# A change to a kernel

A Trainium2 kernel in raw Bass. Each change is traced through the code before it is run; then its result is given, and at the end why.

## The inputs

From the reference program:

~~~python
D_MODEL = 1024
BATCH = 1
SEQ = 256
DEPTH = 2
GRID_W = 64
CTX_LEN = 256
N_MIXERS = 2
MIXER_ATTN = 0
MIXER_POOL = 1
N_HEADS = 8
HEAD_DIM = 64
V_DIM = 2 * HEAD_DIM
QK_WIDTH = N_HEADS * 2 * HEAD_DIM
V_WIDTH = N_HEADS * V_DIM
ROPE_BASE = 10000.0
ROPE_PAIRS_PER_AXIS = HEAD_DIM // 4
POOL_WINDOWS = (2, 4, 8, 16)
N_POOL_GROUPS = len(POOL_WINDOWS)
POOL_GROUP = D_MODEL // N_POOL_GROUPS
D_FF = -(-8 * D_MODEL // (3 * 256)) * 256
Q_BLOCK = 128
ALPHA = (2.0 * DEPTH) ** 0.25
BETA = (8.0 * DEPTH) ** -0.25
LN_EPS = 1e-5
N_MOD = 6
N_ATTN_LAYERS = (DEPTH + 1) // 2
N_POOL_LAYERS = DEPTH // 2
DEPTH_2 = 1
NORM_EPS = 1e-6
REL_BUCKETS = 32
REL_MAX_DIST = 2048
A_HEADS = 8
A_IDX_HEADS = 4
A_IDX_DIM = 64
A_TOPK_MAX = 256
B_HEADS = 8
B_KV_HEADS = 2
B_GROUP = B_HEADS // B_KV_HEADS
B_CMP_LEN = 32
B_CMP_STRIDE = 16
B_SEL_LEN = 64
B_SEL_TOPK_MAX = 16
B_WINDOW = 512
B_Q_BLOCK = 64
C_GROUPS = ((128, 1), (512, 4), (2048, 16))
C_HEADS_PER_GROUP = 4
C_PAD = 2048
def setup_inputs(seed=0):
    out = dict(first_inputs(seed))
    for name, value in second_inputs(seed + 1).items():
        if name != "x":
            out[name + "_2"] = value
    return out
def setup_inputs(seed=0):
    import zlib
    import numpy as np
    out = dict(_drawn_inputs(seed))
    spreads = {}
    factors = {'b_mod': 4.26,
     'attn_lambda': 8.0,
     'attn_subln_g': 22.889,
     'pool_scale': 20.444,
     'qk_norm_g_2': 3.462}
    for name, (base, spread) in spreads.items():
        noise = np.random.default_rng([zlib.crc32(name.encode()), seed]).standard_normal(out[name].shape)
        drawn = base * np.exp(spread * noise) if base else spread * noise
        out[name] = jnp.asarray(drawn.astype(out[name].dtype))
    for name, factor in factors.items():
        out[name] = (out[name] * factor).astype(out[name].dtype)
    return out
~~~

## The kernel

This version passes the check below. Parts that the changes do not touch are left out, as marked.

~~~python
from contextlib import ExitStack
import numpy as np
import concourse.bass as bass
from concourse import mybir
F32 = mybir.dt.float32
F32R = mybir.dt.float32r
ALU = mybir.AluOpType
ACT = mybir.ActivationFunctionType
AX = mybir.AxisListType.X
P = 128
SEQ = 256
TT = SEQ // P
D = 1024
KC = D // P
NB = 512
# ... lines 16 to 23 left out
D_FF = -(-8 * D // (3 * 256)) * 256
# ... lines 25 to 42 left out
REL_HEADS = 28
SROW = 384
# ... lines 45 to 58 left out
MODS = 2
# ... lines 60 to 66 left out
def shape_constants():
# ... lines 68 to 82 left out
    d = SEQ - 1 - np.arange(SROW)
# ... lines 84 to 90 left out
    rowmask = np.zeros((REL_HEADS, SROW), np.float32)
# ... lines 92 to 105 left out
def w_panels(a):
    out = []
    def add(key, w, kg, chunks, lo, hi, at=None):
# ... lines 109 to 112 left out
        for nb in range(FNB):
# ... lines 114 to 124 left out
    for nb, kg in QKV_ORDER:
        add(("qkv", nb, kg), a["attn_w_qkv"][0], kg, PK, nb * NB, nb * NB + NB)
    for kg in range(2):
        for nb in range(2):
# ... lines 129 to 133 left out
    for nb, (lo, hi) in enumerate(Z_BLOCKS[:Z_BESIDE]):
# ... lines 135 to 140 left out
    for kind, nb, br, kg in DENSE:
# ... lines 142 to 144 left out
        elif kind == "mix":
            lo = MIX + br * D + nb * NB
# ... lines 147 to 150 left out
        for nb in range(2):
# ... lines 152 to 154 left out
def build(nc, a, out, scratch):
    panels = w_panels(a)
    panel_at = {key: i for i, (key, *_) in enumerate(panels)}
    with ExitStack() as ctx:
        def sb(name, cols, parts=P):
            return ctx.enter_context(nc.sbuf_tensor(name, [parts, cols], F32))
        def sem(name):
            return ctx.enter_context(nc.semaphore(name))
        def v3(ap, a_):
            return ap.rearrange("p (a b) -> p a b", a=a_)
# ... lines 165 to 168 left out
        ring = [sb(f"ring{i}", PK * NB) for i in range(RING)]
# ... lines 170 to 177 left out
        big = sb("big", 16384)
# ... lines 179 to 181 left out
        aux = sb("aux", 12288)
        x_tok = sb("x_tok", TT * D)[:].rearrange("p (t n) -> p t n", t=TT)
        y_tok = sb("y_tok", TT * D)[:].rearrange("p (t n) -> p t n", t=TT)
        table = sb("table", P + TT * 2 * HD + SEQ + TT * N_CMP)
        ident = table[:, 0:P]
        rope_cos = table[:, P:P + SEQ]
        causal = table[:, P + 4 * HD:P + 4 * HD + SEQ]
        cmp_mask = v3(table[:, P + 4 * HD + SEQ:], TT)
# ... lines 190 to 195 stand in the diff
        cs = sb("cs", 46)
        modacc_raw = sb("modacc", MODS * NB)
        modacc = v3(modacc_raw[:], MODS)
        tmp = v3(sb("tmp", 2 * NB)[:], 2)
        small = sb("small", 368)
        ln_cols = v3(sb("ln_cols", 8 * KC)[:], 8)
        rms_z, rms_half = small[:, 16:18], small[:, 18:20]
# ... lines 203 to 209 stand in the diff
        kT = v3(big[:, 2048:6144], HEADS)
        v_tok = v3(big[:, 6144:10240], 4)
        swap, rope_sin = big[:, 11776:11904], big[:, 11904:12160]
# ... lines 213 to 231 left out
        bias = v3(aux[:, 0:REL_HEADS * SEQ], REL_HEADS)
# ... lines 233 to 241 left out
        pT = [aux[:, 7680 + NB * i:7680 + NB * i + NB] for i in range(3)] + \
             [modacc_raw[:, NB:2 * NB], y_flat[:, SLOT:SLOT + NB]]
        z_sq = v3(aux[:, 11264:12288], TT)
        rel = v3(aux[:, 10240:10240 + 4 * SEQ], 4)
        v_spread = modacc_raw[:, 0:NB].rearrange("p (g h n) -> p g h n", g=2, h=4)
# ... lines 247 to 250 left out
        xc = modacc_raw[:, 0:4 * 16 * N_CMP].rearrange("p (k l n) -> p k l n", k=4, l=16)
        cmp_k = srow[0:N_CMP, :]
        ckd = v3(cmp_k[:, 0:2 * P], 2)
        vcmp = v3(cmp_k[:, 2 * P:], 2)
        kcT = v3(sb("kcT", 2 * N_CMP)[:], 2)
        pcT = v3(table[:, P:P + 2 * P], 2)
        colsrc, possrc, oh_sb, rm_sb, rel_sb = (
            big[0:N_COLS, 0:P], big[0:32, 128:256], big[0:32, 256:640], big[0:REL_HEADS, 640:1024],
            big[0:32, 1024:1024 + REL_HEADS])
        lam_in = v3(big[:, 1100:1356], 4)
        lnsrc = big[0:8 * KC, 1356:1356 + P]
        banks_raw = ctx.enter_context(nc.psum_tensor("bank", [P, 8 * NB], F32))
# ... lines 263 to 279 left out
        srow_done, srow_stored, bias_landed = sem("srow_done"), sem("srow_stored"), sem("bias_landed")
# ... lines 281 to 316 left out
        POOLS = {"gemm": (0, 1, 2, 3, 4, 5), "misc": (6, 7), "z": (0, 1, 2, 3), "side": (4, 5, 6, 7), "unit": (0, 1, 4, 5, 6), "mix": (2, 3), "O2": (7,),
# ... lines 318 to 324 left out
        def result(eng, key):
            b, n = where[key]
            eng.wait_ge(filled[b], n)
            return psum[b]
        def empties(ins, key):
            ins.then_inc(emptied[where[key][0]], 1)
        def wait_emptied(eng, key):
            b, n = where[key]
            eng.wait_ge(emptied[b], n)
# ... lines 334 to 367 left out
        def splitter(one):
            nxt = [0]
            def split_to(i):
                while nxt[0] <= min(i, len(panels) - 1):
                    if nxt[0] in ordinal:
                        one(nxt[0])
# ... lines 374 to 383 left out
        FIRST = (0, 2, 1, 3)
        COMPS = (2, 3, 4, 9, 5, 6, 7, 8, 10, 11)
        N_FIRST, N_HALVES = 4, 2 * len(COMPS)
        turn_of = {comp: i for i, comp in enumerate(COMPS)}
# ... lines 388 to 393 left out
        def mod_half_panel(eng, m):
            if m < MODS:
                result(eng, ("modrow", N_FIRST - MODS + m))
            else:
                eng.wait_ge(mod_acc, m - MODS + 1)
            l, comp = divmod(COMPS[m // 2], 6)
# ... lines 400 to 405 stand in the diff
        HALF_AT.update({("ffn1", 1): 18, ("ffn1", 2): 19})
        COMP_AT = {("ffn0", 0): 9, ("ffn0", 3): 5, ("ffn0", 6): 6, ("ffn0", 9): 7, ("ffn1", 4): 11}
        N_SMALL_LOADS = len(small_loads)
# ... lines 409 to 483 left out
        def _(pe):
            released = [0]
            next_panel = [0]
            def take(key, pool="gemm"):
                b = POOLS[pool][turn[pool] % len(POOLS[pool])]
                turn[pool] += 1
                if uses[b]:
                    pe.wait_ge(emptied[b], uses[b])
                uses[b] += 1
                where[key] = (b, uses[b])
                return psum[b]
            def fills(ins, key):
                ins.then_inc(filled[where[key][0]], 1)
# ... lines 497 to 507 left out
            def mm(o, l, r, start, stop, **kw):
                return nc.tensor.matmul(o, l, r, start=start, stop=stop, **kw)
            def product(o, ls, rs_, start, stop, **kw):
                pairs = [(0, 0)] if len(ls) == 1 else [(0, 0), (0, 1), (1, 0)]
                for n, (x, y) in enumerate(pairs):
                    ins = mm(o, ls[x], rs_[y], start and n == 0, stop and n == len(pairs) - 1, **kw)
                return ins
            def sweeps(stage, key, chunks, inputs):
                for wx, hx in ((0, 0), (1, 0), (0, 1)):
                    if wx:
                        wait_lo(pe, panel_at[key])
                    for c in chunks:
# ... lines 520 to 522 left out
                        elif not wx:
# ... lines 524 to 533 left out
            def gemm(stage, lhs, tts, nb, width, groups, inputs=lambda c: (), pool="gemm"):
                banks = {tt: take((stage, nb, tt), pool) for tt in tts}
                last = groups[-1][1] - 1
                for kg, (lo, hi) in enumerate(groups):
                    w = panel((stage, nb, kg), nb > 0)
                    if nb == 0:
                        for c, wx, hx, first, final in sweeps(stage + "_h", (stage, nb, kg), range(lo, hi), inputs):
                            for tt in tts:
                                ins = mm(banks[tt][:, 0:width], lhs(tt, c)[hx], w[wx][:, c - lo, :],
                                         first and kg == 0, final and c == last)
                                if final and c == last:
                                    fills(ins, (stage, nb, tt))
                    else:
                        for tt in tts:
# ... lines 548 to 550 left out
                            if hi - 1 == last:
                                fills(ins, (stage, nb, tt))
                    release((stage, nb, kg), ins, (stage, nb, tts[-1]) if hi - 1 == last else None)
            def gemm_by_tile(stage, lhs, groups, inputs, sums={}, pool="gemm", early=None):
                last = groups[-1][1] - 1
                for kg, (lo, hi) in enumerate(groups):
                    final = hi - 1 == last
                    both = (stage, 1, kg) not in panel_at
                    for nb in range(2):
# ... lines 560 to 563 left out
                        if by_sweeps:
                            if kg == 0:
                                for tt in range(TT):
                                    take((stage, nb, tt), pool)
                            for c, wx, hx, head, end in sweeps("mixed", (stage, nb, kg), range(lo, hi), inputs):
                                for tt in range(TT):
                                    ins = mm(psum[where[(stage, nb, tt)][0]], lhs(tt, c)[hx], w[wx][:, c - lo, :],
                                             head and kg == 0, end and final)
                                    if end and final:
                                        fills(ins, (stage, nb, tt))
                        for tt in () if by_sweeps else range(TT):
                            if kg == 0:
                                take((stage, nb, tt), pool)
# ... lines 577 to 582 left out
                            if final:
                                fills(ins, (stage, nb, tt))
# ... lines 585 to 590 left out
            def keep_busy(pool, n):
# ... lines 592 to 594 left out
                for _ in range(n):
                    mm(psum[b][:, 0:P], ident, ident, True, True)
            def transposes(key, sources, pool="gemm"):
                bank = take(key, pool)
# ... lines 599 to 601 left out
                fills(ins, key)
            def mod_rows_first(n, pool):
                pe.wait_ge(mod_landed[n % MODS], 16 * (n // MODS + 1))
                bank = take(("modrow", n), pool)
                for j in range(KC):
                    q = 32 * (j % 4)
                    ins = mm(bank[q:q + 32, :], cs[:, 2 * j:2 * j + 32], modring[n % MODS][:, j, :], j < 4, j >= 4)
                fills(ins, ("modrow", n))
            def mod_columns_first(n, pool):
                wait_emptied(pe, ("modrow", n))
                bank = take(("modcol", n), pool)
                for s in range(4):
                    ins = mm(bank[:, 2 * s:2 * s + 2], modacc[:, n % MODS, s * P:(s + 1) * P], quarter2[:, :], True, True)
                fills(ins, ("modcol", n))
            def mod_sums(comp):
                pe.wait_ge(mod_acc, 2 * turn_of[comp] + 2)
                if mod_is_row(comp):
# ... lines 619 to 629 stand in the diff
                    for ch in range(KC):
                        if ch % PK == 0:
                            pe.wait_ge(xn_done if tt else xn_first, 2 * version + 1 + ch // PK)
                        key = turned(stage, ch)
                        if tt == 0 and ch % 2 == 0:
                            take(key, pools[ch // PK])
                        part = turned_part(psum[where[key][0]], ch)
                        ins = nc.tensor.transpose(part[:, tt * P:(tt + 1) * P], y_tok[:, tt, ch * P:(ch + 1) * P], ident)
                        if tt == TT - 1 and ch % 2:
                            fills(ins, key)
            def token_tile(x, c, tt):
                return [x_[:, c, tt * P:(tt + 1) * P] for x_ in x]
            def ffn(name):
                for nb in range(FNB):
                    banks = [take((name, "g", nb)), take((name, "u", nb))]
                    for kg in range(2):
# ... lines 646 to 651 left out
                        if nb == 0:
                            for c, wx, hx, head, end in sweeps(name + "_h", (name + "_in", nb, kg),
                                                               range(kg * PK, kg * PK + PK),
                                                               lambda c: (turned(name + "_h", c),)):
                                for half in range(2):
                                    for s in range(2):
                                        lo = half * 256 + s * P
                                        ins = mm(banks[half][:, s * 256:s * 256 + 256], w[wx][:, c - kg * PK, lo:lo + P],
                                                 hT[hx][:, c, :], head and kg == 0 and s == 0, end and kg == 1,
                                                 skip_group_check=True)
                                    if end and kg == 1:
                                        fills(ins, (name, "gu"[half], nb))
                        else:
                            for half in range(2):
                                for s in range(2):
                                    for c in range(PK):
                                        ins = block(half, s, c)
# ... lines 669 to 674 stand in the diff
                             lambda c: ((name, "u", c // 2),), {2: 8, 5: 10} if name == "ffn0" else {})
            pe.wait_ge(table_landed, 16)
            pe.wait_ge(cols_landed, 16 * N_SMALL_LOADS)
            transposes("cols", [colsrc], "pre")
            transposes("ln_cols", [lnsrc], "pre")
            transposes("pos", [possrc], "pre")
            fills(mm(take("srow", "pre")[0:REL_HEADS, 0:SROW], rel_sb, oh_sb, True, True), "srow")
# ... lines 682 to 695 left out
            def keys(hg, kg, j):
# ... lines 697 to 699 left out
                if kg == 0:
                    take(("K", h), "dense")
# ... lines 702 to 705 left out
                if kg == 1:
                    fills(ins, ("K", h))
                if j == 3:
                    release(key, ins, ("K", h) if kg == 1 else None)
            def queries(hg, kg, between=None):
                key = ("qkv", hg, kg)
                w = panel(key)
                for pr in range(2):
                    if kg == 0:
                        take(("Q", 2 * hg + pr), "out" if hg == 0 else "dense")
# ... lines 716 to 722 left out
                    if kg == 1:
                        fills(ins, ("Q", 2 * hg + pr))
# ... lines 725 to 727 left out
            def vals(hg, kg, tt):
# ... lines 729 to 731 left out
                if kg == 0:
                    take(("V", hg, tt), "dense")
# ... lines 734 to 737 left out
                if kg == 1:
                    fills(ins, ("V", hg, tt))
                if tt == 3:
                    release(key, ins, ("V", hg, tt) if kg == 1 else None)
            def swap_keys(pr):
# ... lines 743 to 745 left out
                fills(mm(v3(take(("swapK", pr), "misc"), 2), swap, kT[:, 2 * pr:2 * pr + 2, SEQ:], True, True), ("swapK", pr))
            def swap_queries(pr):
                wait_emptied(pe, ("Q", pr))
                fills(mm(v3(take(("swapQ", pr), "misc"), 2), swap, qT[:, 2 * pr:2 * pr + 2, :], True, True), ("swapQ", pr))
            def scores(u):
# ... lines 751 to 753 left out
                for m in range(2):
                    rows = slice(m * HD, (m + 1) * HD)
                    fills(mm(take(("S", u, m), "score"), qT[rows, h, qt * P:(qt + 1) * P], kT[rows, h, :],
                             True, True), ("S", u, m))
            def turn_probs(u):
                pe.wait_ge(probs_done, u + 1)
                transposes(("PT", u), [prob[u % 8][:, kb * P:(kb + 1) * P] for kb in range(4)], "misc")
            def values(u):
                hg, qt, j = UNITS0[u]
                h = 4 * hg + j
                if u % 4 == 0:
                    take(("O", u // 4), "out")
# ... lines 766 to 769 left out
                for kb in range(4):
                    ins = mm(o[:, j * P:(j + 1) * P], probs_turned(u)[:, kb * P:(kb + 1) * P],
                             v_tok[:, kb, h * P:(h + 1) * P], kb == 0, kb == 3)
                if u % 4 == 3:
                    fills(ins, ("O", u // 4))
            def late_columns():
                for n in (2, 3):
                    mod_columns_first(n, "misc")
            def early_keys():
                key = ("qkv", 2, 0)
                w = panel(key, False)
                for h in range(4):
                    take(("K", h), "dense")
                for x, y in ((0, 0), (1, 0), (0, 1)):
# ... lines 784 to 788 left out
                    for c in range(PK):
                        if y:
                            wait_emptied(pe, ("pre", c))
                        elif not x:
                            pe.wait_ge(h_hi, c + 1)
                        for h in range(4):
                            ins = mm(psum[where[("K", h)][0]], w[x][:, c, h * P:(h + 1) * P], hcT[y][:, c, :],
                                     (x, y, c) == (0, 0, 0), False)
                release(key, ins)
            def late_keys():
                key = ("qkv", 2, 1)
                w = panel(key)
                for c in range(PK):
                    pe.wait_ge(late_tokens, c + 1)
                    for h in range(4):
                        ins = product(psum[where[("K", h)][0]], [x[:, c, h * P:(h + 1) * P] for x in w],
                                      [x[:, PK + c, :] for x in hcT], False, c == PK - 1)
                        if c == PK - 1:
                            fills(ins, ("K", h))
                release(key, ins, ("K", 3))
            def first_keys_and_queries():
                keep_busy("dense", 4)
                early_keys()
                for n in (2, 3):
                    mod_rows_first(n, "misc")
# ... lines 814 to 818 left out
            def second_keys_and_queries():
                for i in range(8):
# ... lines 821 to 826 left out
                    elif i:
                        values(i - 2)
                        values(i - 1)
                    if i == 5:
                        mod_sums(3)
# ... lines 832 to 837 stand in the diff
                mod_sums(4)
            def values_and_scores(hg):
                vals(hg, 0, 0)
                swap_queries(2 * hg)
                swap_queries(2 * hg + 1)
                vals(hg, 0, 1)
                for u in (0, 2, 4):
                    scores(8 * hg + u)
# ... lines 846 to 851 stand in the diff
                    scores(8 * hg + u)
            def o_transposes(hg, pool):
                for g in (2 * hg, 2 * hg + 1):
                    pe.wait_ge(o_done, g + 1)
# ... lines 856 to 862 left out
            def wo_by_sweeps(kg, tts):
                key = ("wo", 0, kg)
                w = held["o", 0] = panel(key, False)
                for wx, hx in ((0, 0), (1, 0), (0, 1)):
                    if wx:
                        wait_lo(pe, panel_at[key])
                    for c in range(PK):
                        if hx:
                            wait_emptied(pe, ("oT", 2 * kg + c // 2))
                        elif not wx:
                            pe.wait_ge(h_hi, HIGHS_BEFORE["oT"] + 2 * kg + c // 2 + 1)
                        for tt in tts:
                            if kg == 0 and (wx, hx, c) == (0, 0, 0):
                                take(("wo", 0, tt), "dense")
                            ins = mm(psum[where[("wo", 0, tt)][0]], token_tile(hT, kg * PK + c, tt)[hx], w[wx][:, c, :],
                                     kg == 0 and (wx, hx, c) == (0, 0, 0), kg == 1 and (wx, hx, c) == (0, 1, PK - 1))
                            if kg == 1 and (wx, hx, c) == (0, 1, PK - 1):
                                fills(ins, ("wo", 0, tt))
                if len(tts) == TT:
                    release(key, ins, ("wo", 0, TT - 1) if kg == 1 else None)
            def wo(nb, kg, tt):
                if tt == 0:
                    held["o", nb] = panel(("wo", nb, kg))
                if kg == 0:
                    take(("wo", nb, tt), "dense")
# ... lines 888 to 891 left out
                if kg == 1:
                    fills(ins, ("wo", nb, tt))
# ... lines 894 to 912 left out
            o_transposes(1, "misc")
# ... lines 914 to 917 left out
            x_transposes_by_tile("ffn0_h", 0, ("out", "misc"), ("misc", 10))
            ffn("ffn0")
            keep_busy("misc", 4)
            pe.wait_ge(poolm_landed, 16)
            for kt in range(TT):
                for ch in range(KC):
                    if ch % PK == 0:
                        pe.wait_ge(xn_done if kt else xn_first, 3 + ch // PK)
                    if kt == 0:
                        take(("pl", ch), "gemm" if ch < len(POOLS["gemm"]) else "misc")
                    bank = psum[where[("pl", ch)][0]]
                    ins = mm(bank[:, 0:SEQ], y_tok[:, kt, ch * P:(ch + 1) * P],
                             pool_m[:, kt * 4 + ch // 2, :], kt == 0, kt == TT - 1)
                    if kt == TT - 1:
                        fills(ins, ("pl", ch))
            w, = panel(("pool", 0, 0))
            for nb in range(2):
                for tt in range(TT):
                    for ch in range(PK * nb, PK * nb + PK):
                        wait_emptied(pe, ("pl", ch))
                    bank = take(("poolw", nb, tt))
                    for g in (2 * nb, 2 * nb + 1):
                        for c in range(2):
                            ins = mm(bank[:, (g % 2) * 256:(g % 2) * 256 + 256],
                                     pooledT[:, 2 * g + c, tt * P:(tt + 1) * P], w[:, 2 * g + c, :],
                                     c == 0, c == 1)
                    fills(ins, ("poolw", nb, tt))
            release(("pool", 0, 0), ins, ("poolw", 1, TT - 1))
            x_transposes_by_tile("ffn1_h", 2, ("gemm", "misc"), ("misc", 12))
            turn["gemm"] = 4
            ffn("ffn1")
            x_transposes_by_tile("z_h", 3, ("gemm", "misc"), ("misc", 10))
            dense_w = {}
            def dense_piece(piece, pool):
# ... lines 952 to 955 left out
                if kg == 0:
                    take(key + (tt,), pool)
# ... lines 958 to 970 left out
                if last:
                    fills(ins, key + (tt,))
                if tt == TT - 1:
                    release(key + (kg,), ins, key + (tt,) if last else None)
            def scores2(u, pool):
# ... lines 976 to 981 left out
                for half, s in order:
# ... lines 983 to 985 left out
                    if b not in banks:
                        banks[b] = take(("S2", u, b), pool)
                    ends[b] = mm(banks[b][:, lo:lo + nk], ft[rows, qb, qt * P:(qt + 1) * P], ft[rows, kb, 0:nk],
                                 True, True)
                for b, ins in ends.items():
                    fills(ins, ("S2", u, b))
# ... lines 992 to 998 left out
            def values2(u):
# ... lines 1000 to 1002 left out
                if at == 0:
                    take(key, "O2")
                bank = psum[where[key][0]]
                outs = [bank[half * HD:(half + 1) * HD, at * P:(at + 1) * P] for half in range(2)]
                if kind == "B":
# ... lines 1008 to 1010 left out
                    for half in range(2):
                        mm(outs[half], v_spread[:, pr // 2, 2 * (pr % 2) + half, :], pcT[:, qt, :], True, False)
                for i in range(prob_chunks(u)):
                    wait_emptied(pe, ("PT2", u, i))
                for s in range(segs):
                    for kb in range(nkb):
                        for half in range(2):
                            b = (half * segs + s) * nkb + kb
                            col = value_column(kind, 2 * pr + half, s)
                            ins = mm(outs[half], z[:, kb, col:col + HD],
                                     probs_turned2(u, b // 4)[:, b % 4 * P:(b % 4 + 1) * P],
                                     kind != "B" and s == 0 and kb == 0, s == segs - 1 and kb == nkb - 1)
                if at == 3:
                    fills(ins, key)
            def cmp_scores():
                wait_emptied(pe, "kcT")
                banks = [take(("cmpS", half), "cmp") for half in range(2)]
                for qt in range(TT):
                    for i in range(4):
                        for half in range(2):
                            rows = slice(half * HD, (half + 1) * HD)
                            lo = (qt * 4 + i) * 16
                            ins = mm(banks[half][:, lo:lo + N_CMP], ft[rows, 8 + i, qt * P:(qt + 1) * P],
                                     kcT[rows, i // 2, :], True, True)
                            if qt == TT - 1 and i == 3:
                                fills(ins, ("cmpS", half))
            def cmp_values():
                pe.wait_ge(spread_done, 1)
                fills(mm(take("v_rows", "cmp")[:, 0:2 * HD], spread, cmp_k[:, 2 * P:], True, True), "v_rows")
# ... lines 1040 to 1043 left out
            def features(*firsts, pool="z"):
                for b0 in firsts:
                    n = 1 if b0 in (4, 7) else 2
                    transposes(("ft", b0), [ft_source(b0 + j, tt) for j in range(n) for tt in range(TT)], pool)
            def index_scores(qt):
                nk = (qt + 1) * P
                for b0 in (5, 7):
                    wait_emptied(pe, ("ft", b0))
                for j in range(2):
                    rows = slice(j * HD, (j + 1) * HD)
                    bank = take(("I", qt, j), "z")
                    for pr in range(2):
                        ins = mm(bank[:, pr * 256:pr * 256 + nk], ft[rows, 5 + pr, qt * P:(qt + 1) * P],
                                 ft[rows, 7, 0:nk], True, True)
                    fills(ins, ("I", qt, j))
# ... lines 1059 to 1061 left out
            def compress():
                w, = panel(("cmp", 0, 0))
                pe.wait_ge(xc_done, 1)
                bank = take("cmp", "z")
                for i in range(4):
                    kv = i // 2
                    for l in range(16):
                        ins = mm(bank[0:N_CMP, i * HD:(i + 1) * HD], xc[:, i, l, :], w[:, kv * 16 + l, :],
                                 l == 0, l == 15)
                fills(ins, "cmp")
# ... lines 1072 to 1103 left out
            for b0 in (8, 10, 12, 14):
                wait_emptied(pe, ("ft", b0))
# ... lines 1106 to 1111 left out
            for u in range(len(UNITS2)):
# ... lines 1113 to 1115 left out
                if u + AHEAD < len(UNITS2):
                    if u + AHEAD == 8:
                        for b0 in (16, 18, 20, 22, 24, 26):
                            wait_emptied(pe, ("ft", b0))
                    if u + AHEAD == 12:
                        for b0 in (0, 2, 4):
                            wait_emptied(pe, ("ft", b0))
# ... lines 1123 to 1154 left out
        def _(act):
# ... lines 1156 to 1181 left out
            def bias_row(dst, l, comp, sem_):
                row_load(dst, a["b_mod"][l, comp * D:(comp + 1) * D], sem_)
# ... lines 1184 to 1218 left out
            for n in (0, 1):
                wait_emptied(act, ("modcol", n))
# ... lines 1221 to 1226 left out
            for n in (2, 3):
                wait_emptied(act, ("modcol", n))
            for ch in range(PK, KC):
                wait_emptied(act, ("pre", ch))
                for part, slot in ((CONTEXT, 2), (LATENT, 0)):
                    ins = nc.scalar.activation(hcT[0][:, ch, part], whole[:, ch, part], ACT.Identity,
                                               **shifted(slot, slot + 1)(ch))
# ... lines 1234 to 1263 left out
            def o_highs(hg):
                for pr in (2 * hg, 2 * hg + 1):
                    nc.scalar.activation(hT[0][:, 2 * pr:2 * pr + 2, :], v3(result(act, ("oT", pr))[:, :], 2), ACT.Copy,
                                         scale=cols[:, COL_SUB:COL_SUB + 1]).then_inc(h_hi, 1)
# ... lines 1268 to 1293 left out
            act.dma_start(scratch, srow[:, :].unsqueeze(1).broadcast_to([REL_HEADS, P, SROW])).then_inc(srow_stored, 16)
# ... lines 1295 to 1334 left out
            def gain(col):
                return lambda ch: dict(scale=cols[:, col + ch:col + ch + 1])
# ... lines 1337 to 1371 left out
            def features(*firsts):
                for b0 in firsts:
                    n = 1 if b0 in (4, 7) else 2
                    src = v3(result(act, ("ft", b0))[:, 0:n * SEQ], n)
                    if b0 in FT_GAIN:
                        g = COL_QK + FT_GAIN[b0]
                        ins = nc.scalar.activation(ft[:, b0:b0 + n, :], src, ACT.Copy, scale=cols[:, g:g + 1])
                    else:
                        ins = nc.scalar.activation(ft[:, b0:b0 + n, :], src, ACT.Copy)
                    empties(ins, ("ft", b0))
# ... lines 1382 to 1505 left out
        def _(dve):
            steps = [0]
            V = nc.vector
            def step(ins):
                ins.then_inc(dve_step, 1)
                steps[0] += 1
            def settle():
                dve.wait_ge(dve_step, steps[0])
# ... lines 1514 to 1523 left out
            def lows(stage, dst, shift=None, scale=None, chunks=range(KC)):
                assert highs[0] == HIGHS_BEFORE[stage] + chunks[0]
                for ch in chunks:
# ... lines 1527 to 1539 left out
                    elif scale is not None:
# ... lines 1541 to 1545 left out
            def mod_col(slot):
                return lambda ch: modcol[:, slot, ch:ch + 1]
            def gain(col):
                return lambda ch: cols[:, col + ch:col + ch + 1]
            step(V.memset(cs[:, 16:46], 0.0))
            step(V.memset(ones[:, :], 1.0))
            step(V.memset(neghalf[:, :], -0.5))
            step(V.memset(quarter2[:, :], 0.0))
            settle()
            for q in range(0, P, 32):
                step(V.memset(quarter2[q:q + 2, 1:2], 1.0))
            settle()
# ... lines 1558 to 1563 stand in the diff
            empties(V.tensor_copy(cols[:, :], bank[:, 0:N_COLS]), "cols")
            wait_emptied(dve, "cols")
            step(V.tensor_scalar(cols[:, COL_SUB:COL_SUB + 1], cols[:, COL_SUB:COL_SUB + 1], 1.0 - LAM_INIT, None,
                                 ALU.mult))
            empties(V.tensor_copy(ln_cols, v3(result(dve, "ln_cols")[:, 0:8 * KC], 8)), "ln_cols")
            empties(V.tensor_copy(posT[:, :], result(dve, "pos")[:, 0:32]), "pos")
            bank = result(dve, "srow")
            empties(V.tensor_tensor(srow[:, :], bank[0:REL_HEADS, 0:SROW], rm_sb, ALU.add), "srow")
            wait_emptied(dve, "srow")
# ... lines 1573 to 1582 left out
            def mod_copy(n):
                if n >= MODS:
                    result(dve, ("modcol", n - MODS))
                empties(V.tensor_copy(modacc[:, n % MODS, :], result(dve, ("modrow", n))[:, :]), ("modrow", n))
            def mod_first(n):
                comp, half = divmod(FIRST[n], 2)
                src = result(dve, ("modcol", n))[:, 0:8].rearrange("p (s c) -> p c s", c=2)
                bcol = cols[:, COL_BMOD + comp * KC + half * 4:COL_BMOD + comp * KC + half * 4 + 4]
                step(V.scalar_tensor_tensor(modcol[:, comp, half * 4:half * 4 + 4], src[:, 0, :], float(comp),
                                            bcol, ALU.add, ALU.add))
                empties(V.scalar_tensor_tensor(modcol[:, 2 + comp, half * 4:half * 4 + 4], src[:, 1, :],
                                               float(comp), bcol, ALU.add, ALU.add), ("modcol", n))
                wait_emptied(dve, ("modcol", n))
            def low_tokens(ch):
# ... lines 1597 to 1600 left out
                if ch % 2:
                    for lo, slot in ((0, 2), (SEQ, 0)):
                        step(V.tensor_scalar(full[:, lo:lo + SEQ], bank[:, lo:lo + SEQ], mod_col(slot + 1)(ch),
                                             mod_col(slot)(ch), ALU.mult, ALU.add))
                    settle()
                empties(V.tensor_tensor(hcT[1][:, ch, :], full, hcT[0][:, ch, :].bitcast(F32), ALU.subtract), ("pre", ch))
            def mod_product(m, js=range(KC // 2)):
                if js[0] == 0:
                    dve.wait_ge(mod_landed[m % MODS], 16 * (N_FIRST // MODS + m // MODS + 1))
                    if m == 0:
                        for n in (2, 3):
                            result(dve, ("modcol", n))
                    elif m % 2 == 0:
                        comp = COMPS[m // 2 - 1]
                        result(dve, ("mod", comp, 1 if mod_is_row(comp) else 0))
                w = modhalf[m % MODS]
                for j in js:
                    jj = (m % 2) * (KC // 2) + j
                    c = cs[:, 2 * jj:2 * jj + 1]
                    if jj == 0:
                        ins = V.tensor_scalar(modacc_raw[:, :], w[:, j, :], c, None, ALU.mult)
                    else:
                        settle()
                        if j == 0:
                            dve.wait_ge(mod_acc, m)
                        ins = V.scalar_tensor_tensor(modacc_raw[:, :], w[:, j, :], c, modacc_raw[:, :], ALU.mult, ALU.add)
                    if j < KC // 2 - 1:
# ... lines 1628 to 1633 stand in the diff
                        cols_ = slice(half * NB, half * NB + NB)
                        bank = result(dve, ("mod", comp, half))
                        dst = (g1row if comp % 6 == 2 else g2row)[:, cols_]
# ... lines 1637 to 1649 stand in the diff
            mod_first(1)
            split_to(0)
            for ch in range(PK):
# ... lines 1653 to 1661 left out
            for ch in range(PK, KC):
# ... lines 1663 to 1665 left out
                for lo, slot in ((0, 2), (SEQ, 0)):
                    step(V.tensor_scalar(full[:, lo:lo + SEQ], full[:, lo:lo + SEQ], mod_col(slot + 1)(ch),
                                         mod_col(slot)(ch), ALU.mult, ALU.add))
# ... lines 1669 to 1724 left out
            def o_lows(hg):
                for pr in (2 * hg, 2 * hg + 1):
# ... lines 1727 to 1730 left out
                    empties(V.scalar_tensor_tensor(hT[1][:, part, :], v3(bank[:, :], 2), cols[:, COL_SUB:COL_SUB + 1],
                                                   hT[0][:, part, :].bitcast(F32), ALU.mult, ALU.subtract), ("oT", pr))
            def maxima_and_mixes(hg, m):
                first = panel_at[("qkv", 4 + hg, 0)]
                maxima(8 * hg)
                for u in range(1, 8):
                    maxima(8 * hg + u)
                    combine(8 * hg + u - 1)
                    if u == 1:
# ... lines 1740 to 1745 stand in the diff
                combine(8 * hg + 7)
            split_to(3)
            mod_product(0)
# ... lines 1749 to 1753 left out
            split_to(5)
            maxima_and_mixes(0, 1)
            mod_finish(2)
# ... lines 1757 to 1763 stand in the diff
            split_to(9)
            mod_product(5)
# ... lines 1766 to 1775 stand in the diff
            mod_product(7, [0, 1])
            split_to(14)
            mod_product(7, [2, 3])
# ... lines 1779 to 1804 left out
            def residual_stats(stage, gate, used, last):
# ... lines 1806 to 1813 left out
                if stage == "ffn0_out":
                    mod_finish(10)
# ... lines 1816 to 1857 left out
            def fold_norm(slot, shift_comp, gain_at):
                shift, scale = modcol[:, slot, :], modcol[:, slot + 1, :]
                t = small[:, 240:248]
                for comp in (shift_comp, shift_comp + 1):
                    wait_mod(comp)
# ... lines 1863 to 1867 left out
            def ffn(name):
                for nb in range(FNB):
# ... lines 1870 to 1876 left out
                    step(V.tensor_tensor(t, t, bank[:, :], ALU.mult))
                    settle()
                    hi, lo = (x[:, 2 * nb:2 * nb + 2, :] for x in ffT)
                    step(V.tensor_copy(hi, v3(t, 2)))
# ... lines 1881 to 1887 stand in the diff
            fold_norm(4, 3, 0)
            residual_stats("wo", g1row, g1_used, last_panel("wo", 1))
            lows_and_splits("ffn0_h", last_panel("wo", 1), mod_col(4), mod_col(5))
            x_from_normalised(0)
# ... lines 1892 to 1902 left out
            step(V.tensor_tensor(shift_sums, shift_sums, modcol[:, 0, :].unsqueeze(2).broadcast_to([P, KC, SEQ]), ALU.mult))
            split_to(first + 5)
            mod_finish(8)
# ... lines 1906 to 1917 left out
            for ch in range(KC):
                empties(V.scalar_tensor_tensor(pooledT[:, ch, :], result(dve, ("pl", ch))[:, 0:SEQ], modcol[:, 1, ch:ch + 1],
# ... lines 1920 to 1924 left out
            g1 = cols[:, COL_N1:COL_N1 + KC]
# ... lines 1926 to 1932 left out
            def mean_square(n):
                dve.wait_ge(ssq_done, n)
                V.tensor_scalar(small[:, 24:26], small[:, 20:22], 1.0 / D, RMS_EPS, ALU.mult, ALU.add)\
# ... lines 1936 to 1939 left out
            def rms_first_half(tt):
                dve.wait_ge(ssq_done, TT + tt + 1)
                step(V.tensor_scalar(small[:, 26 + tt:27 + tt], small[:, 20 + tt:21 + tt], 1.0 / D, RMS_EPS,
                                     ALU.mult, ALU.add))
            def rms_mean(tt):
                dve.wait_ge(ssq_done, 2 * TT + tt + 1)
                settle()
                V.scalar_tensor_tensor(small[:, 24 + tt:25 + tt], small[:, 22 + tt:23 + tt], 1.0 / D,
                                       small[:, 26 + tt:27 + tt], ALU.mult, ALU.add).then_inc(var_done, 1)
            def rms_tile(tt):
                inverse_root()
                for sl in (slice(0, NB), slice(NB, D)):
# ... lines 1952 to 1995 left out
            def normed_keys():
                for tt in range(TT):
                    for idx, col, slot in ((SS_AK, AK, 0), (SS_KS, BKS, 2), (SS_KS + 1, BKS + HD, 3),
                                           (SS_KW, BKW, 4), (SS_KW + 1, BKW + HD, 5)):
                        step(V.tensor_scalar(v3(kdup[:, tt, slot, :], 2),
# ... lines 2001 to 2024 left out
            def compressed_keys():
                bank = result(dve, "kcT")
                src = bank[:, 0:2 * P].rearrange("p (g n) -> p g n", g=2)[:, :, 0:N_CMP]
                empties(V.tensor_scalar(kcT, src, cols[:, COL_QK + 3:COL_QK + 4], None, ALU.mult), "kcT")
# ... lines 2029 to 2361 left out
        def _(sp):
# ... lines 2363 to 2370 left out
            for i, (key, srcs, chunks, width) in enumerate(panels):
# ... lines 2372 to 2378 left out
                slot = raw_panel(i)
                for src, lo, n in srcs:
                    sp.dma_start(slot[:, :, lo:lo + n], src).then_inc(w_landed[i % RING], 16)
                if i == RING:
                    row_load(g1row, a["b_mod"][0, 2 * D:3 * D], g_landed[2])
                if key == ("ffn1_in", 6, 0):
                    sp.wait_ge(srow_stored, 16)
# ... lines 2386 to 2410 left out
~~~

## The check

Each version is built for the chip and then run in the instruction-level simulator with its race detector on. The run must end, and the outputs must be finite and agree with the reference within bounds. A version can fail by a data race, a semaphore race, a deadlock, NaN or inf, wrong values, a read of memory that it has not written, or a refusal by the build. The simulator fills memory that was never written with NaN and refuses most reads of bytes that still belong to an earlier tile.

## Change 1, to the kernel above

~~~diff
--- before.py
+++ after.py
@@ -190,6 +190,7 @@
         ones = sb("ones", P)
         neghalf = sb("neghalf", 24)
         quarter2 = sb("quarter2", 2)
+        quarter4 = sb("quarter4", 4)
         cols = sb("cols", N_COLS)
         modcol = v3(sb("modcol", 64)[:], 8)
         cs_in = v3(sb("cs_in", 16)[:], 2)
@@ -203,7 +204,8 @@
         ss = v3(small[:, 128:128 + 2 * SS_N], TT)
         rs = v3(small[:, 224:224 + 2 * SS_N], TT)
         gates = small[:, 320:368].rearrange("p (t h g) -> p t h g", t=TT, h=8)
-        srow = sb("srow", SROW, REL_HEADS)
+        srow_raw = sb("srow", SROW)
+        srow, mod_rows = srow_raw[0:REL_HEADS, :], srow_raw[:, 0:D // 4]
         posT = sb("posT", 32)
         lam = sb("lam", 8)
         qT = v3(big[:, 0:2048], HEADS)
@@ -400,6 +402,7 @@
             j0 = (m % 2) * (KC // 2)
             rows = a["w_mod"][l, :, comp * D:(comp + 1) * D].rearrange("(p j) n -> p j n", j=KC)
             eng.dma_start(modhalf[m % MODS], rows[:, j0:j0 + KC // 2, :]).then_inc(mod_landed[m % MODS], 16)
+        IN_TWO_STEPS = (3, 4, 9, 6, 7)
         def mod_is_row(comp):
             return comp in (2, 5, 8, 11)
         HALF_AT = {("ffn0", nb): m for nb, m in ((0, 8), (1, 9), (3, 10), (4, 11), (6, 12), (7, 13), (9, 14))}
@@ -619,11 +622,23 @@
                     for half in range(2):
                         bank = take(("mod", comp, half), "misc")
                         fills(mm(bank[:, :], ones[:, :], modacc[:, half, :], True, True), ("mod", comp, half))
+                elif comp in IN_TWO_STEPS:
+                    bank = take(("mod", comp, 0), "misc")
+                    for q in range(4):
+                        ins = mm(bank[32 * q:32 * q + 32, 0:D // 4], ones[:, 0:32],
+                                 modacc_raw[:, q * (D // 4):(q + 1) * (D // 4)], True, True)
+                    fills(ins, ("mod", comp, 0))
                 else:
                     bank = take(("mod", comp, 0), "misc")
                     for j in range(KC):
                         ins = mm(bank[:, j:j + 1], modacc_raw[:, j * P:(j + 1) * P], ones[:, 0:1], True, True)
                     fills(ins, ("mod", comp, 0))
+            def mod_columns(comp):
+                wait_emptied(pe, ("mod", comp, 0))
+                bank = take(("mod", comp, 1), "misc")
+                for s in range(2):
+                    ins = mm(bank[:, 4 * s:4 * s + 4], mod_rows[:, s * P:(s + 1) * P], quarter4[:, :], True, True)
+                fills(ins, ("mod", comp, 1))
             def x_transposes_by_tile(stage, version, pools, idle):
                 keep_busy(*idle)
                 for tt in range(TT):
@@ -669,6 +684,8 @@
                                 if kg == 1:
                                     fills(ins, (name, "gu"[half], nb))
                         release((name + "_in", nb, kg), ins, (name, "u", nb) if kg == 1 else None)
+                    if COMP_AT.get((name, nb - 1)) in IN_TWO_STEPS:
+                        mod_columns(COMP_AT[(name, nb - 1)])
                     if (name, nb) in COMP_AT:
                         mod_sums(COMP_AT[(name, nb)])
                 gemm_by_tile(name + "_out", lambda tt, c: token_tile(ffT, c, tt), OUT_GROUPS,
@@ -832,6 +849,7 @@
                 queries(1, 0)
                 values(6)
                 values(7)
+                mod_columns(3)
                 swap_keys(2)
                 swap_keys(3)
                 queries(1, 1)
@@ -846,6 +864,8 @@
                     scores(8 * hg + u + 1)
                     for i in (u + 2, u + 3):
                         vals(hg, i // 4, i % 4)
+                    if (hg, u) == (1, 0):
+                        mod_columns(4)
                 if hg == 1:
                     o_transposes(0, "dense")
                 for u in (6, 7):
@@ -1558,6 +1578,10 @@
             for q in range(0, P, 32):
                 step(V.memset(quarter2[q:q + 1, 0:1], 1.0))
                 step(V.memset(quarter2[q:q + 1, 1:2], 0.0))
+            step(V.memset(quarter4[:, :], 0.0))
+            settle()
+            for q in range(4):
+                step(V.memset(quarter4[32 * q:32 * q + 1, q:q + 1], 1.0))
             settle()
             V.memset(small[:, 47:48], 0.0).then_inc(consts_done, 1)
             bank = result(dve, "cols")
@@ -1628,6 +1652,9 @@
                         step(ins)
                     else:
                         ins.then_inc(mod_acc, 1)
+            def mod_rows_copy(comp):
+                dve.wait_ge(srow_stored, 16)
+                empties(V.tensor_copy(mod_rows, result(dve, ("mod", comp, 0))[:, 0:D // 4]), ("mod", comp, 0))
             def mod_finish(comp):
                 if mod_is_row(comp):
                     for half in range(2):
@@ -1637,13 +1664,20 @@
                         dve.wait_ge(g_landed[comp % 6], 16 * (comp // 6 + 1))
                         empties(V.tensor_tensor(dst, bank[:, :], dst, ALU.add), ("mod", comp, half))
                 else:
-                    bank = result(dve, ("mod", comp, 0))
                     b0 = COL_BMOD + comp * KC
                     slot = {3: 4, 4: 5, 6: 0, 7: 1, 9: 6, 10: 7}[comp]
-                    empties(V.scalar_tensor_tensor(modcol[:, slot, :], bank[:, 0:KC], 1.0 if comp in (4, 7, 10) else 0.0,
-                                                   cols[:, b0:b0 + KC], ALU.add, ALU.add), ("mod", comp, 0))
+                    one = 1.0 if comp in (4, 7, 10) else 0.0
+                    if comp in IN_TWO_STEPS:
+                        bank = result(dve, ("mod", comp, 1))
+                        empties(V.scalar_tensor_tensor(v3(modcol[:, slot, :], 4),
+                                                       bank[:, 0:KC].rearrange("p (s q) -> p q s", s=2), one,
+                                                       v3(cols[:, b0:b0 + KC], 4), ALU.add, ALU.add), ("mod", comp, 1))
+                    else:
+                        bank = result(dve, ("mod", comp, 0))
+                        empties(V.scalar_tensor_tensor(modcol[:, slot, :], bank[:, 0:KC], one,
+                                                       cols[:, b0:b0 + KC], ALU.add, ALU.add), ("mod", comp, 0))
             def wait_mod(comp):
-                wait_emptied(dve, ("mod", comp, 1 if mod_is_row(comp) else 0))
+                wait_emptied(dve, ("mod", comp, 1 if mod_is_row(comp) or comp in IN_TWO_STEPS else 0))
             mod_copy(0)
             mod_copy(1)
             mod_first(0)
@@ -1740,6 +1774,8 @@
                         split_to(first + 2)
                     if 2 <= u <= 5:
                         mod_product(m, [u - 2])
+                    if (hg, u) == (1, 2):
+                        mod_finish(4)
                     if hg == 1 and u == 6:
                         o_lows(0)
                 split_to(first + 3)
@@ -1757,7 +1793,7 @@
             mod_product(2)
             mod_product(3)
             split_to(8)
-            mod_finish(3)
+            mod_rows_copy(3)
             head_var(0)
             head_norm(0)
             mod_product(4)
@@ -1766,10 +1802,11 @@
             split_to(10)
             turn_pair("K", 2)
             turn_pair("K", 3)
+            mod_finish(3)
             head_var(1)
+            mod_rows_copy(4)
             split_to(11)
             head_norm(1)
-            mod_finish(4)
             turn_pair("Q", 2)
             turn_pair("Q", 3)
             maxima_and_mixes(1, 6)
@@ -1881,7 +1918,11 @@
                     settle()
                     ins = V.tensor_tensor(lo, v3(t, 2), hi.bitcast(F32), ALU.subtract)
                     empties(ins, (name, "u", nb))
-                    if (name, nb) in COMP_AT:
+                    if COMP_AT.get((name, nb - 1)) in IN_TWO_STEPS:
+                        mod_finish(COMP_AT[(name, nb - 1)])
+                    if COMP_AT.get((name, nb)) in IN_TWO_STEPS:
+                        mod_rows_copy(COMP_AT[(name, nb)])
+                    elif (name, nb) in COMP_AT:
                         mod_finish(COMP_AT[(name, nb)])
                     if (name, nb) in HALF_AT:
                         mod_product(HALF_AT[(name, nb)], range(KC // 4))
~~~

### Trace

1. Hunks, in order.
 - `quarter4`: new [128, 4] fp32 SBUF tensor.
 - `srow` becomes rows 0:28 of `srow_raw` [128, 384]. `mod_rows` is its columns 0:256 on all 128 partitions.
 - `IN_TWO_STEPS = (3, 4, 9, 6, 7)`.
 - `mod_sums`: four matmuls into the four quadrants of one misc bank. `mod_columns`: takes a second misc bank, key `("mod", comp, 1)`.
 - PE calls `mod_columns` in `ffn`, after `values(7)`, and at (hg, u) == (1, 0).
 - DVE initialises `quarter4`, gains `mod_rows_copy` with a wait on `srow_stored`, and gets a new `mod_finish` and `wait_mod`.
 - DVE calls move: copy(3), finish(3), copy(4), finish(4) at (1, 2), and the pairs in `ffn`.

2. Space. The old `srow` [28, 384] already reserved 1536 bytes on every partition, so `srow_raw` adds nothing. `quarter4` adds 16 bytes. The full sum cannot be formed, because RING and other sizes are left out.

3. Does the first step produce the right rows? For q = 0..3, `bank[32q:32q+32, 0:256]` = `ones[:, 0:32]`ᵀ @ `modacc_raw[:, 256q:256q+256]`. K = 128, M = 32, N = 256, and the output starts at 0, 32, 64 and 96, which are legal column tiles. `modacc_raw` is 2 * 512 = 1024 wide, so q = 3 ends exactly at 1024. Each start flag clears only its own quadrant's bits (Trainium skill, PSUM page). All 128 partitions by 256 columns are written, so the copy of `[:, 0:256]` reads nothing unwritten. The fill comes once, on q = 3, and matmuls complete in order.

4. Does the second step select the right numbers? `quarter4` is zeroed, settled, then `[32q, q]` = 1, and settled again. Output `bank[p, 4s+q]` = `mod_rows[32q, 128s+p]`, which is the sum for column 256q + 128s + p, chunk 2q + s. Trips: (q=0, s=0) gives chunk 0, (q=1, s=1) gives 3, (q=3, s=1) gives 7. `mod_finish` reads bank columns as "p (s q) -> p q s" with s = 2, and the destination `v3(modcol[:, slot, :], 4)` is [p, 4, 2], index 2q + s. The bias view has the same form. The values agree. The s = 1 start clears bits but not the data of columns 0:4, and nothing accumulates there.

5. Are the operands legal? The copy goes PSUM to SBUF in fp32. `scalar_tensor_tensor` takes one PSUM tensor and one SBUF tensor. The stationary operand is 128 columns and the moving one 4. All start at partition 0, except the memsets and the first step's outputs at 32q.

6. Can PE read `quarter4` too early? `mod_columns` first executes `wait_emptied(pe, ("mod", comp, 0))`. That increment belongs to the DVE copy, issued after the settle that follows the memsets. Ordered.

7. Can a new copy overwrite `mod_rows` while PE reads it? The sequence on DVE is copy(3), finish(3), copy(4), finish(4), copy(9), and so on. `mod_finish` waits for `result(dve, ("mod", comp, 1))`, whose fill is on the last matmul of `mod_columns`. In `ffn0`: copy(9) at nb 0, finish(9) at 1, copy(6) at 6, finish(6) at 7, copy(7) at 9, finish(7) at 10. FNB's line is left out, but D_FF = 2816 and 256 columns per nb give 11, so nb = 10 exists. Each pair closes before the next copy.

8. Can `modacc_raw` be overwritten before its reads? `mod_product(4)` waits for `("mod", 3, 0)`; the index 0 key is still the one filled after all reads of `modacc_raw`. The same holds for m = 6, 8, 12 and 14. For m = 8 the wait is on `("mod", 9, 0)`, filled at PE nb 0.

9. Who else holds the `srow` bytes? The early mask add writes them and the ACT DMA to `scratch` reads them; the copy waits `srow_stored` >= 16, the full increment, so the read is over. Afterwards `cmp_k` reuses rows 0:N_CMP, long after finish(7) on the same DVE stream. The old handle's uses (`srow[:, :]`, `srow[0:N_CMP, :]`) are valid slices of the new view.

10. Deadlock around comp 3? PE: `mod_sums(3)` at i = 5, more units, `queries(1, 0)`, `values(6)`, `values(7)`, `mod_columns(3)`, `swap_keys(2)`. DVE: copy(3) after `split_to(8)`, where finish(3) once stood, before `head_var(0)`. It needs only `("mod", 3, 0)` and `srow_stored`. Later PT takes of that misc bank wait for this copy just as they did for the finish. finish(3) comes after K pairs 2 and 3, whose swaps PE issues directly after `mod_columns(3)`, so it finds its fill.

11. Comp 4? PE sums it at the end of `second_keys_and_queries`; its gate is `mod_acc` >= 6, met by products 4 and 5. DVE copy(4) follows `head_var(1)`. PE `mod_columns(4)` comes after scores 8 and 9 and vals 2 and 3. The preceding uses of the misc banks are those of `scores(9)`, emptied by ACT's `exps(9)` after `maxima(9)`, at u = 1 of `maxima_and_mixes(1, 6)`. DVE at u = 2 has done maxima(10), which needs scores(10), issued after `mod_columns(4)`. No cycle.

12. Does the wait on `srow_stored` itself close a cycle? Its only increment is on the ACT DMA after left-out lines 1268 to 1293. If ACT must first finish work that depends on `head_norm(0)`, such as `o_highs(0)`, then copy(3) never proceeds, since `head_norm(0)` stands behind it on DVE. `o_highs` is defined just above that gap, but its calls are not printed. DVE writes `srow` early and the DMA needs nothing later. The printed lines do not show the DMA behind attention work. This stays the main open risk.

13. Other waits on changed keys: `wait_mod` uses index 1 for the five comps, so `fold_norm(4, 3, 0)` waits for the final write of slots 4 and 5. Comp 10 keeps index 0, and rows 5, 8, 11 keep their path. Any ACT wait on such keys is left out.

14. Weighing. Layout, banks, accumulate bits and reuse of `mod_rows` all close. The riskiest new access is the copy into the `srow` bytes; `dve.wait_ge(srow_stored, 16)` closes it as a race. What remains is a possible hang if ACT issues that store after the first attention half. The forecast is a pass, with deadlock as the alternative.

Verdict before the run: it passes the check (chance of passing: 66 in 100).

### Result

The version deadlocked.

~~~text
DeadlockException: Deadlock detected!
simulate(): machine quiescent with 25 timeline(s) still parked — deadlock:
  core 0 I-11353: parked on SemWait { wait: SyncWait { sync_type: semaphore, id: 159, ant_name: Some("var_done"), wait_mode: sem_ge_imm, wait_value: Some(2), wait_reg: None }, receive_overhead_ns: 35 }
  core 0 I-11527: parked on SemWait { wait: SyncWait { sync_type: semaphore, id: 101, ant_name: Some("bank_filled1"), wait_mode: sem_ge_imm, wait_value: Some(4), wait_reg: None }, receive_overhead_ns: 0 }
  core 0 I-8014: parked on SemWait { wait: SyncWait { sync_type: semaphore, id: 100, ant_name: Some("bank_filled0"), wait_mode: sem_ge_imm, wait_value: Some(4), wait_reg: None }, receive_overhead_ns: 8 }
[cut]
~~~

## Trying a fix

The printed waits are `var_done` >= 2, `bank_filled1` >= 4 and `bank_filled0` >= 4; the rest is cut. None names DVE or PE, and the first is likely GpSimd waiting for `head_var(1)`. Pool misc has two banks. PE takes one for `("mod", 3, 1)` in `mod_columns(3)`, the other for swapK 2, and the first again for swapK 3. That take waits for the bank to be emptied by `mod_finish(3)`. The change put this finish after `turn_pair("K", 3)`, which needs swapK 3, so the circle closes before `head_var(1)`; step 10 counted only fills. The finish has to come before that turn. Between turns 2 and 3 is safest: the fill it awaits precedes swapK 2. Comp 4 and the `ffn` pairs show no such circle.

~~~diff
--- before.py
+++ after.py
@@ -1802,6 +1802,6 @@
             split_to(10)
             turn_pair("K", 2)
+            mod_finish(3)
             turn_pair("K", 3)
-            mod_finish(3)
             head_var(1)
             mod_rows_copy(4)
~~~

After K turn 2, the fill of `("mod", 3, 1)` is already certain, so the finish empties the bank and PE can issue swapK 3. `mod_rows_copy(4)` still follows the finish, and no count or space changes. Remaining risks are a store of `srow` behind attention work, which would also stop `var_done`, and a left-out ACT wait on an index 0 key. The two-bank circle is certain from printed lines, which favours a pass. Chance of passing: 80 in 100.

The patched version passed the check.

The pass confirms that the place of `mod_finish(3)` decided the hang; the patched version was not run on a chip. The patch cures the fault and keeps the two-step sums. It gives up only the finish's place behind turn 3. That `turn_pair` needs swapK 3 rests on a body left out, so the circle was not "certain from printed lines". Step 10 did not count "only fills": it also followed the copy's release to "Later PT takes".

## Why change 1 failed

The deciding rule is in `take`: before it reuses a bank, PE waits with `pe.wait_ge(emptied[b], uses[b])`, and `"misc": (6, 7)` leaves one bank between a take and its reuse. Before the change, PE took no misc bank for comp 3 directly before the K swaps, and DVE emptied the bank of its sums in `mod_finish(3)` after `split_to(8)`, ahead of K turns 2 and 3. The skill's page on hangs lists an unsatisfiable set of semaphore waits as a cause, so a chip would hang too (not run).

The trace in hindsight. Step 10 noted that PE issues the swaps "directly after `mod_columns(3)`" and concluded that `mod_finish(3)` "finds its fill". That checks whether the bank gets filled, but not whether PE can reach the swap that DVE waits for first. The same step followed the misc bank of `("mod", 3, 0)` through its copy, but never the bank of `("mod", 3, 1)`. Step 11 did ask about misc banks for comp 4, which was the right question in the wrong place.

Step 12 called the `srow_stored` wait the main open risk. The patched version keeps that wait in `mod_rows_copy`, ahead of `head_norm(0)`, and passes, so it was no fault in the simulator. Step 14 repeated the error of step 10 when it said that the banks "all close". Its forecast of a pass named deadlock as the alternative, but for that other reason.

To carry over. When a change adds a take from a small rotating bank pool, or moves the release of one, count the takes up to the reuse of its bank, and check that the consumer engine empties that bank before it waits for the product of the reusing take or of anything the producer issues after it.
